# A change to a kernel

A Trainium2 kernel in raw Bass. Each change is traced through the code before it is run; then its result is given, and at the end why.

## The inputs

From the reference program:

~~~python
D_MODEL = 1024
BATCH = 1
SEQ = 256
DEPTH = 4
N_MIXERS = 3
N_CONV_LAYERS = (DEPTH + 2) // 3
N_POOL_LAYERS = (DEPTH + 1) // 3
N_ATTN_LAYERS = DEPTH // 3
CONV_WIDTH = 3
POOL_WINDOWS = (2, 4, 8, 16)
N_POOL_GROUPS = len(POOL_WINDOWS)
POOL_GROUP_CH = D_MODEL // N_POOL_GROUPS
HEAD_DIM = 128
N_HEADS = D_MODEL // (2 * HEAD_DIM)
Q_BLOCK = 128
NUM_BUCKETS = 32
MAX_DISTANCE = 128
D_FF = ((8 * D_MODEL // 3 + 255) // 256) * 256
EPS = 1e-6
DEPTH_2 = 2
D_MIX = D_MODEL
ATT_HEAD_DIM = 64
ATT_WIDTH = D_MIX // 2
ATT_HEADS = ATT_WIDTH // ATT_HEAD_DIM
DILATED_GROUPS = ((128, 1), (512, 4), (2048, 16))
ROPE_THETA = 500000.0
ROPE_DIM = ATT_HEAD_DIM // 4
MLSTM_WIDTH = D_MIX - ATT_WIDTH
MLSTM_HEADS = 4
MLSTM_HEAD_DIM = MLSTM_WIDTH // MLSTM_HEADS
MLSTM_CHUNK = 64
CONV_WIDTH_2 = 5
N_GATES = 4
IN_WIDTH = 3 * ATT_WIDTH + 4 * MLSTM_WIDTH + N_GATES * MLSTM_HEADS
D_FF_2 = ((8 * D_MODEL // 3 + 127) // 128) * 128
N_NORMS = 6
NORM_EPS = 1e-6
NEG_BIG = -1e30
def setup_inputs(seed=0):
    out = dict(first_inputs(seed))
    for name, value in second_inputs(seed + 1).items():
        if name != "x":
            out[name + "_2"] = value
    return out
def setup_inputs(seed=0):
    import zlib
    import numpy as np
    out = dict(_drawn_inputs(seed))
    spreads = {}
    factors = {'conv_b_2': 8.0}
    for name, (base, spread) in spreads.items():
        noise = np.random.default_rng([zlib.crc32(name.encode()), seed]).standard_normal(out[name].shape)
        drawn = base * np.exp(spread * noise) if base else spread * noise
        out[name] = __import__('jax').numpy.asarray(drawn.astype(out[name].dtype))
    for name, factor in factors.items():
        out[name] = (out[name] * factor).astype(out[name].dtype)
    return out
~~~

## The kernel

This version passes the check below. Parts that the changes do not touch are left out, as marked.

~~~python
from contextlib import ExitStack
import numpy as np
import concourse.bass as bass
from concourse import mybir
F32 = mybir.dt.float32
F32R = mybir.dt.float32r
ALU = mybir.AluOpType
ACT = mybir.ActivationFunctionType
AX = mybir.AxisListType
P = 128
S = 256
H = S // P
D = 1024
KC = D // P
FF = 2816
W = 256
UNIT = KC * W
# ... lines 18 to 27 stand in the diff
CONV_ROWS = 48
CONV2_ROWS = 80
SMALL = 144
def shape_tables():
# ... lines 32 to 62 left out
    for g, w in enumerate((2, 4, 8, 16)):
        lo, hi = np.maximum(tt - w // 2, 0), np.minimum(tt + w - 1 - w // 2, S - 1)
# ... lines 65 to 74 left out
    at, cols, parts = {}, 0, []
    for name, a in t.items():
        a = np.asarray(a, np.float32).reshape(P, -1)
        at[name] = (cols, a.shape[1])
# ... lines 79 to 81 left out
COUNT = {"conv": 16, "ffn": 3 * FFN_STEPS, "pool": 1, "attn": 16, "mix": 18}
# ... lines 83 to 95 left out
    for n, kind in enumerate(kinds):
        st = {"kind": kind, "n": n, "u0": u0, "half": n >= 8 and kind == "ffn"}
# ... lines 98 to 104 left out
class Seen:
    def __init__(self):
        self.n = {}
    def next(self, sem, k=1):
        self.n[sem.name] = self.n.get(sem.name, 0) + k
        return self.n[sem.name]
    def skip(self, sem, k):
        self.n[sem.name] = self.n.get(sem.name, 0) + k
    def now(self, sem):
        return self.n.get(sem.name, 0)
def build(nc, a, tab_at, tables, out, only=None):
# ... lines 116 to 121 left out
    def chunks(ap):
        return ap.rearrange("(c p) n -> p c n", p=P)
# ... lines 124 to 134 left out
    with ctx:
        def sb(name, shape, dt=F32, scope=ctx):
            return scope.enter_context(nc.sbuf_tensor(name, shape, dt))
        def sem(name):
            return ctx.enter_context(nc.semaphore(name))
        with ExitStack() as g:
            raw = [sb(f"raw{i}", [P, UNIT], scope=g) for i in range(LO_RING)]
        w_lo = [sb(f"w_lo{i}", [P, UNIT], F32R) for i in range(LO_RING)]
# ... lines 143 to 150 stand in the diff
        ident = sb("ident", [P, P])
        small = sb("small", [P, SMALL])
# ... lines 153 to 155 left out
        rstd = sb("rstd", [P, 8])
        with ExitStack() as g:
            rows_a = sb("rows_a", [P, P], scope=g)
            rows_b = sb("rows_b", [16, P], scope=g)
        with ExitStack() as g:
            h_hi = [sb(f"h_hi{i}", [P, 2, S], F32R, g) for i in range(2)]
            h_lo = [sb(f"h_lo{i}", [P, 2, S], F32R, g) for i in range(2)]
            gate = sb("gate", [P, 2, S], scope=g)
            h_full = sb("h_full", [P, 2, S], scope=g)
            u_pad = sb("u_pad", [P, 2, S + 2], scope=g)
            conv_a = sb("conv_a", [P, 2, S], scope=g)
            conv_b = sb("conv_b", [P, 2, S], scope=g)
# ... lines 168 to 173 stand in the diff
            windows = sb("windows", [P, H, 4, S], scope=g)
            pool_scale = sb("pool_scale", [P, D], scope=g)
# ... lines 176 to 244 left out
        prod = h_full
        cell = Y[:, :, 0:512]
        cell_sq = Y[:, :, 512:D]
        psum = ctx.enter_context(nc.psum_tensor("psum", [P, 8, 512], F32))
        def bank(b):
            return psum[:, b, :]
        def pair(b):
            return psum[:, b, :].rearrange("p (c n) -> p c n", c=2)
        def acc(h):
            return psum[:, 2 * h:2 * h + 2, :].rearrange("p b n -> p (b n)")
        raw_loaded = [sem(f"raw_loaded{i}") for i in range(LO_RING)]
        hi_ready = sem("hi_ready")
        lo_ready = sem("lo_ready")
        unit_used = sem("unit_used")
# ... lines 259 to 267 left out
        xn_ready = sem("xn_ready")
        xnT_done = sem("xnT_done")
# ... lines 270 to 276 stand in the diff
        full_ready = sem("full_ready")
        hh_ready = sem("hh_ready")
        h_ready = sem("h_ready")
        acc_done = sem("acc_done")
# ... lines 281 to 320 left out
        cell_scaled = sem("cell_scaled")
        stored = sem("stored")
# ... lines 323 to 332 stand in the diff
                sp.dma_start(X[:, h, :], a["x"][0, h * P:(h + 1) * P, :]).then_inc(x_loaded[h], 16)
            def load_rows(dst, source):
                sp.dma_start(dst, source).then_inc(conv_rows_loaded, 16)
            load_x(0)
            load(0, chunks(a["conv_w_in"][0])[:, :, D:D + W])
            sp.dma_start(ident[:], tables[:, tab_at["ident"][0]:tab_at["ident"][0] + P]).then_inc(ident_loaded, 16)
# ... lines 339 to 342 left out
            load_rows(rows_b[:], a["conv_b_2"].rearrange("l (k p) -> (l k) p", p=P))
            for st in stages:
# ... lines 345 to 368 stand in the diff
                    for i in range(D // W):
                        for part in (1, 2, 0):
                            c0 = part * D + i * W
# ... lines 372 to 381 stand in the diff
                    w_in, w_out = chunks(a["attn_w_qkv"][0]), a["attn_w_o"][0]
                    for i, (part, c) in enumerate(ATTN_UNITS):
                        c0 = ATTN_PARTS[part] + c * W
# ... lines 385 to 387 left out
                else:
                    w_in, w_out = chunks(a["mix_w_in_2"][st["layer"]]), a["mix_w_out_2"][st["layer"]]
                    for i, (part, c) in enumerate(MIX_UNITS):
                        c0 = MIX_PARTS[part] + c * W
# ... lines 392 to 394 left out
            for h in range(H):
                sp.wait_ge(x_ready, 2 * H * (len(stages) - 1) + 2 * (h + 1))
                sp.dma_start(out[0, h * P:(h + 1) * P, :], X[:, h, :]).then_inc(stored, 16)
            sp.wait_ge(stored, 16 * H)
        @block.tensor
        def _(pe):
            seen = Seen()
            def three(dst, l_hi, l_lo, r_hi, r_lo, first, last, loose=False):
# ... lines 403 to 423 stand in the diff
            def feature_half(u, b, c):
                hi, lo = unit_there(u, KC)
                cols = slice(c * P, (c + 1) * P)
                for k in range(KC):
                    mm = three(pair(b)[:, c, :], hi[:, k, cols], lo[:, k, cols],
                               xT_hi[:, k, :], xT_lo[:, k, :], k == 0, k == KC - 1)
                return mm
            def token_unit(u, b):
# ... lines 432 to 452 stand in the diff
                    for k in range(2):
                        mm = three(bank(2 * h + half), x_hi[:, k, rows], x_lo[:, k, rows],
                                   hi[:, k, cols], lo[:, k, cols], first and k == 0, last and k == 1,
                                   loose=True)
# ... lines 457 to 518 stand in the diff
                near = P - 8
                for g in range(4):
# ... lines 521 to 526 left out
                hi, lo = unit_there(u, KC)
                for h in range(H):
                    rows = slice(h * P, (h + 1) * P)
                    for g in range(4):
                        if h == 0:
                            pe.wait_ge(xt_ready, seen.next(xt_ready))
# ... lines 533 to 539 left out
            def attn(u):
# ... lines 541 to 591 left out
                xs = [(xT_hi[:, 2 * j:2 * j + 2, :], xT_lo[:, 2 * j:2 * j + 2, :]) for j in range(4)]
# ... lines 593 to 610 left out
            def mix(u):
# ... lines 612 to 716 left out
                def head_out(hd):
# ... lines 718 to 724 left out
                    r0 = 64 * (hd % 2)
# ... lines 726 to 760 left out
                xs = [(xT_hi[:, 2 * j:2 * j + 2, :], xT_lo[:, 2 * j:2 * j + 2, :]) for j in range(4)]
# ... lines 762 to 764 left out
                out_half(u + 14, *xs[0], 1, True, False).then_inc(unit_used, 1)
                pe.wait_ge(xt_ready, seen.next(xt_ready, 2))
                out_unit(u + 15, *xs[1], False)
                pe.wait_ge(xn_ready, seen.next(xn_ready))
# ... lines 769 to 775 left out
                pe.wait_ge(xt_ready, seen.next(xt_ready, 2))
                last_units(u + 16, xs[2:])
                for s, k in ((in_read, 14), (rope_done, 4), (at_ready, 8), (head_ready, 3), (num_read, 8),
                             (dec_ready, 1), (lg_read, 1)):
                    seen.skip(s, k)
# ... lines 781 to 788 stand in the diff
                    pe.wait_ge(bias_loaded, seen.next(bias_loaded, 16 * 2))
                    pe.matmul(bank(7)[0:4, :], relb[:], hot[:], start=True, stop=True).then_inc(start_done, 1)
                if st is not stages[-1] and stages[st["n"] + 1]["kind"] != "pool":
# ... lines 792 to 795 left out
        def _(act):
            seen = Seen()
            cursor = [0]
# ... lines 799 to 817 stand in the diff
            def square_sum(source, col):
                if squares_written[0]:
                    act.wait_ge(ss_ready, squares_written[0])
                squares_written[0] += 1
                act.activation(squares[:, 0:source.shape[1]], source, ACT.Square, scale=1.0 / 32,
                               accum_out=ssum[:, col:col + 1]).then_inc(ss_ready, 1)
            def transposed(h):
# ... lines 825 to 873 stand in the diff
                    act.wait_ge(xnT_done, seen.next(xnT_done))
                    copy(xT_hi[:, 2 * g:2 * g + 2, :], pair(4 + g)).then_inc(xt_hi, 1)
                if st is not stages[-1]:
# ... lines 877 to 936 left out
            def mix(st):
# ... lines 938 to 1031 left out
                for b in range(2):
                    act.wait_ge(xnT_done, seen.next(xnT_done))
                    copy(xT_hi[:, 4 + 2 * b:6 + 2 * b, :], pair(6 + b)).then_inc(xt_hi, 1)
# ... lines 1035 to 1045 left out
            transposed(1)
            if len(stages) > 1:
                load_gain(gain_pre, stages[1], 0, gain_pre_loaded)
# ... lines 1049 to 1058 stand in the diff
                            continue
                        if (h, b) == (1, 1):
                            result_of(end - 1)
# ... lines 1062 to 1073 stand in the diff
                        transposed(1)
                        if new is not stages[-1]:
                            load_gain(gain_pre, stages[new["n"] + 1], 0, gain_pre_loaded)
        @block.vector
        def _(dve):
            seen = Seen()
            cursor = [0]
            def link(ins):
                ins.then_inc(dve_step, 1)
# ... lines 1083 to 1152 stand in the diff
                    frm = other if to is dst else dst
                    for c in range(2):
                        tap = taps(t, k0 + c)
# ... lines 1156 to 1158 left out
                        else:
                            ins = dve.scalar_tensor_tensor(out=to[:, c, :], in0=x, scalar=tap, in1=frm[:, c, :],
# ... lines 1161 to 1164 left out
            def conv(st):
                u = st["u0"]
                c0 = (st["layer"] // 3) * 3 * KC
                def taps(t, k):
# ... lines 1169 to 1188 stand in the diff
                for g in range(4):
                    dve.wait_ge(xt_hi, seen.next(xt_hi))
                    c = slice(2 * g, 2 * g + 2)
                    dve.tensor_tensor(xT_lo[:, c, :], pair(4 + g), f32(xT_hi[:, c, :]),
                                      ALU.subtract).then_inc(xt_ready, 1)
            def attn(st):
# ... lines 1195 to 1198 left out
                dve.tensor_tensor_reduce(lam_prod2[:], lam_in[:, 2, :], lam_in[:, 3, :], 1.0, 0.0,
                                         ALU.mult, ALU.add, lam[:, 1:2]).then_inc(lam_dot, 1)
# ... lines 1201 to 1204 left out
                def logits(p):
# ... lines 1206 to 1209 left out
                    ins = dve.tensor_tensor(b[:], pair(6 + p % 2), bias[:, p // 2, :, :], ALU.add)
# ... lines 1211 to 1263 left out
            def mix(st):
                u = st["u0"]
                c0 = CONV_ROWS + st["layer"] * 5 * KC
# ... lines 1267 to 1420 left out
                for h in range(H):
                    ins = dve.tensor_tensor(out_gate[:, h, :], out_gate[:, h, :], cell_gain[:], ALU.mult)
                link(ins)
                dve.wait_ge(cell_scaled, seen.next(cell_scaled))
                for h in range(H):
                    for hd in range(4):
                        c = slice(hd * P, (hd + 1) * P)
                        ins = dve.scalar_tensor_tensor(out=cell[:, h, c], in0=cell[:, h, c],
# ... lines 1429 to 1441 left out
            for h in range(H):
                dve.wait_ge(x_loaded[h], seen.next(x_loaded[h], 16))
                normed_rows(h)
                if h == 0:
                    advance(1)
# ... lines 1447 to 1458 stand in the diff
                    for b in range(2):
                        c = slice(b * 512, (b + 1) * 512)
                        if st["kind"] == "pool":
                            if (h, b) == (1, 1):
                                result_of(end - 1)
                            else:
                                dve.wait_ge(acc_done, 3 * st["n"] + 2 * h + b + 1)
                            dve.tensor_tensor(Y[:, h, c], bank(2 * h + b), pool_scale[:, c],
                                              ALU.mult).then_inc(y_ready, 1)
                            dve.wait_ge(y_ready, seen.next(y_ready))
                            seen.skip(ss_ready, 1)
                            ins = dve.tensor_tensor(pool_y[:, h, c], Y[:, h, c], gain_post[:, c], ALU.mult)
                        else:
                            dve.wait_ge(ss_ready, seen.next(ss_ready))
                            ins = dve.scalar_tensor_tensor(out=Y[:, h, c], in0=bank(2 * h + b),
# ... lines 1474 to 1481 stand in the diff
                    dve.wait_ge(rstd_ready, seen.next(rstd_ready))
                    scaled = pool_y if st["kind"] == "pool" else Y
                    for b in range(2):
                        c = slice(b * 512, (b + 1) * 512)
                        dve.scalar_tensor_tensor(out=X[:, h, c], in0=scaled[:, h, c], scalar=rstd[:, h:h + 1],
                                                 in1=X[:, h, c], op0=ALU.mult, op1=ALU.add).then_inc(x_ready, 1)
# ... lines 1488 to 1496 stand in the diff
            def link(ins):
                ins.then_inc(pool_step, 1)
                pool.wait_ge(pool_step, seen.next(pool_step))
# ... lines 1500 to 1513 left out
            def load(dst, source):
                pool.dma_start(dst, source).then_inc(mixer_loaded, 16)
            def table(name, rows=P):
                c0, n = tab_at[name]
# ... lines 1518 to 1527 left out
            def load_constants(st):
                kind, l = st["kind"], st["layer"]
# ... lines 1530 to 1604 left out
~~~

## The check

Each version is built for the chip and then run in the instruction-level simulator with its race detector on. The run must end, and the outputs must be finite and agree with the reference within bounds. A version can fail by a data race, a semaphore race, a deadlock, NaN or inf, wrong values, a read of memory that it has not written, or a refusal by the build. The simulator fills memory that was never written with NaN and refuses most reads of bytes that still belong to an earlier tile. The race detector takes semaphore waits and drains, with what follows from them, as order. Queue order serves between TensorE's matmuls and transposes, except in the row-tile case below; on another engine it does not order a compute instruction's write after an earlier compute instruction's read, whatever the distance. It also counts as data races, when nothing orders them, two engines on one PSUM bank and 32-partition quadrant, reads included; two matmuls from different row tiles of one tiling mode into one bank and quadrant; and two Pool instructions in which different Q7 cores both read or both write the same 16 partitions, the cores being counted from each operand's start partition. A wait on an engine's compute instruction covers its earlier compute instructions. Most reads of SBUF or PSUM bytes last written under another tensor's name are refused, padding included.

## Change 1, to the kernel above

~~~diff
--- before.py
+++ after.py
@@ -18,10 +18,9 @@
 EPS = 1e-6
 LO_RING = 6
 HI_RING = 4
+H_BUFFERS = 4
+CONV_FIRST = (0, 3, 7, 10)
 FFN_STEPS = FF // W
-LOOP_STEPS = 4
-TURNS = (FFN_STEPS - 3) // LOOP_STEPS
-TURN = 3 * LOOP_STEPS
 LAMBDA_INIT = 0.8 - 0.6 * float(np.exp(-0.3 * 2))
 BIG = 2.0 ** 99
 NB = 32
@@ -143,8 +142,8 @@
         w_hi = [sb(f"w_hi{i}", [P, UNIT], F32R) for i in range(HI_RING)]
         X = sb("X", [P, H, D])
         Y = sb("Y", [P, H, D])
-        xT_hi = sb("xT_hi", [P, KC, S], F32R)
-        xT_lo = sb("xT_lo", [P, KC, S], F32R)
+        xT = sb("xT", [P, KC, 2, S], F32R)
+        xT_hi, xT_lo = xT[:, :, 0, :], xT[:, :, 1, :]
         gain_post = sb("gain_post", [P, D])
         gain_pre = sb("gain_pre", [P, D])
         squares = sb("squares", [P, D])
@@ -168,6 +167,9 @@
             hot = sb("hot", [NB, 2 * S], scope=g)
             relb = sb("relb", [NB, 4], scope=g)
             bias_row = sb("bias_row", [4, 2 * S], scope=g)
+            sb("below_h", [P, 2560], scope=g)
+            h_hi += [sb(f"h_hi{i}", [P, 2, S], F32R, g) for i in range(2, H_BUFFERS)]
+            h_lo += [sb(f"h_lo{i}", [P, 2, S], F32R, g) for i in range(2, H_BUFFERS)]
         with ExitStack() as g:
             pool_y = sb("pool_y", [P, H, D], scope=g)
             sb("below_windows", [P, D], scope=g)
@@ -270,7 +272,11 @@
         xt_hi = sem("xt_hi")
         xt_ready = sem("xt_ready")
         in_read = sem("in_read")
+        gate_low = sem("gate_low")
+        gate_taken = sem("gate_taken")
         gate_ready = sem("gate_ready")
+        up_low = sem("up_low")
+        up_taken = sem("up_taken")
         prod_ready = sem("prod_ready")
         prodT_done = sem("prodT_done")
         u_ready = sem("u_ready")
@@ -323,10 +329,9 @@
         block = ctx.enter_context(nc.Block())
         @block.sync
         def _(sp):
-            def load(u, source, it=None):
+            def load(u, source):
                 if u >= LO_RING:
-                    v = u - LO_RING + 1
-                    sp.wait_ge(unit_used, v if it is None else it * TURN + v)
+                    sp.wait_ge(unit_used, u - LO_RING + 1)
                 dst = raw[u % LO_RING][:].rearrange("p (c n) -> p c n", c=source.shape[1])
                 sp.dma_start(dst, source).then_inc(raw_loaded[u % LO_RING], 16)
             def load_x(h):
@@ -345,24 +350,19 @@
                 u = st["u0"]
                 if st["kind"] == "ffn":
                     w_gate, w_up, w_down, up0 = ffn_sources(st)
-                    def block_in(u, i, it=None):
+                    def block_in(u, i):
                         for n, (w, c) in enumerate(((w_gate, 0), (w_up, up0))):
-                            c0 = c + i * W
-                            c0 = c0 if it is None else it * (LOOP_STEPS * W) + c0
-                            load(u + n, w[:, :, bass.ds(c0, W)], it)
-                    def block_out(u, i, it=None):
-                        r0 = i * W if it is None else it * (LOOP_STEPS * W) + i * W
-                        load(u, chunks(w_down[bass.ds(r0, W), :]), it)
+                            load(u + n, w[:, :, c + i * W:c + (i + 1) * W])
+                    def block_out(u, i):
+                        load(u, chunks(w_down[i * W:(i + 1) * W, :]))
                     block_in(u, 0)
                     block_in(u + 2, 1)
-                    block_out(u + 4, 0)
-                    with sp.Fori(0, TURNS) as it:
-                        for b in range(LOOP_STEPS):
-                            block_in(u + 5 + 3 * b, 2 + b, it)
-                            block_out(u + 7 + 3 * b, 1 + b, it)
-                    block_in(u + 29, FFN_STEPS - 1)
-                    block_out(u + 31, FFN_STEPS - 2)
-                    block_out(u + 32, FFN_STEPS - 1)
+                    for i in range(2, FFN_STEPS):
+                        block_in(u + 3 * i - 2, i)
+                        if i < FFN_STEPS - 1:
+                            block_out(u + 3 * i, i - 2)
+                    for n in range(3):
+                        block_out(u + 30 + n, FFN_STEPS - 3 + n)
                 elif st["kind"] == "conv":
                     ia = st["layer"] // 3
                     w_in, w_out = chunks(a["conv_w_in"][ia]), a["conv_w_out"][ia]
@@ -372,10 +372,11 @@
                             if u:
                                 load(u, w_in[:, :, c0:c0 + W])
                             u += 1
-                        if i:
-                            load(u, chunks(w_out[(i - 1) * W:i * W, :]))
+                        if i == 1:
+                            load(u, chunks(w_out[0:W, :]))
                             u += 1
-                    load(u, chunks(w_out[D - W:, :]))
+                    for i in range(1, D // W):
+                        load(u + i - 1, chunks(w_out[i * W:(i + 1) * W, :]))
                 elif st["kind"] == "pool":
                     load(u, chunks(a["pool_w"][0].rearrange("g c d -> (g c) d")))
                 elif st["kind"] == "attn":
@@ -403,21 +404,32 @@
                 pe.matmul(dst, l_hi, r_hi, start=first, stop=False, skip_group_check=loose)
                 pe.matmul(dst, l_hi, r_lo, start=False, stop=False, skip_group_check=loose)
                 return pe.matmul(dst, l_lo, r_hi, start=False, stop=last, skip_group_check=loose)
-            def unit_there(u, k, it=None):
-                pe.wait_ge(lo_ready, u + 1 if it is None else it * TURN + (u + 1))
+            def unit_there(u, k):
+                pe.wait_ge(lo_ready, u + 1)
                 return [w.rearrange("p (k n) -> p k n", k=k) for w in (w_hi[u % HI_RING][:], w_lo[u % LO_RING][:])]
-            def feature_unit(u, b, it=None):
-                hi, lo = unit_there(u, KC, it)
+            def feature_unit(u, b):
+                hi, lo = unit_there(u, KC)
                 for c in range(2):
                     cols = slice(c * P, (c + 1) * P)
                     for k in range(KC):
                         mm = three(pair(b)[:, c, :], hi[:, k, cols], lo[:, k, cols],
                                    xT_hi[:, k, :], xT_lo[:, k, :], k == 0, k == KC - 1)
                 mm.then_inc(unit_used, 1)
-            def token_half(u, b, h):
+            def stacked_unit(u, b):
+                hi, lo = unit_there(u, KC)
+                for c in range(2):
+                    cols = slice(c * P, (c + 1) * P)
+                    for k in range(KC):
+                        pe.matmul(pair(b + c), hi[:, k, cols], xT[:, k, :, :], start=k == 0, stop=False)
+                        mm = pe.matmul(pair(b + c)[:, 0, :], lo[:, k, cols], xT_hi[:, k, :],
+                                       start=False, stop=k == KC - 1)
+                mm.then_inc(unit_used, 1)
+            def token_half(u, b, h, rows_come=False):
                 hi, lo = unit_there(u, KC)
                 rows = slice(h * P, (h + 1) * P)
                 for k in range(KC):
+                    if rows_come and k % 4 == 0:
+                        pe.wait_ge(xt_ready, seen.next(xt_ready))
                     mm = three(pair(b)[:, h, :], xT_hi[:, k, rows], xT_lo[:, k, rows],
                                hi[:, k, :], lo[:, k, :], k == 0, k == KC - 1)
                 return mm
@@ -432,21 +444,18 @@
                 token_half(u, b, 0)
                 token_half(u, b, 1).then_inc(unit_used, 1)
             def first_units(u, b):
-                pe.wait_ge(xt_ready, seen.next(xt_ready, 2))
-                token_half(u, b, 0)
+                token_half(u, b, 0, rows_come=True)
+                token_half(u + 1, b + 1, 0)
                 transpose_rows(1)
-                token_half(u + 1, b + 1, 0)
-                pe.wait_ge(xt_ready, seen.next(xt_ready, 2))
-                token_half(u, b, 1).then_inc(unit_used, 1)
+                token_half(u, b, 1, rows_come=True).then_inc(unit_used, 1)
                 token_half(u + 1, b + 1, 1).then_inc(unit_used, 1)
-            def product_columns():
-                pe.wait_ge(prod_ready, seen.next(prod_ready))
+            def product_columns(b):
                 for c in range(2):
                     for h in range(H):
-                        mm = pe.transpose(pair(4)[:, c, h * P:(h + 1) * P], prod[:, h, c * P:(c + 1) * P], ident[:])
+                        mm = pe.transpose(pair(b)[:, c, h * P:(h + 1) * P], prod[:, h, c * P:(c + 1) * P], ident[:])
                 mm.then_inc(prodT_done, 1)
-            def out_half(u, x_hi, x_lo, h, first, last, it=None):
-                hi, lo = unit_there(u, 2, it)
+            def out_half(u, x_hi, x_lo, h, first, last):
+                hi, lo = unit_there(u, 2)
                 rows = slice(h * P, (h + 1) * P)
                 for half in range(2):
                     cols = slice(half * 512, (half + 1) * 512)
@@ -457,62 +466,74 @@
                     if last and half == 0:
                         mm.then_inc(acc_done, 1)
                 return mm
-            def out_unit(u, x_hi, x_lo, first, it=None):
-                out_half(u, x_hi, x_lo, 0, first, False, it)
-                out_half(u, x_hi, x_lo, 1, first, False, it).then_inc(unit_used, 1)
-            def last_units(u, xs, before_last=None):
-                out_half(u, *xs[0], 0, False, False)
-                if before_last is not None:
-                    pe.wait_ge(before_last, seen.next(before_last))
-                out_half(u + 1, *xs[1], 0, False, True).then_inc(acc_done, 1)
-                out_half(u, *xs[0], 1, False, False).then_inc(unit_used, 1)
-                out_half(u + 1, *xs[1], 1, False, True).then_inc(unit_used, 1)
+            def out_unit(u, x_hi, x_lo, first):
+                out_half(u, x_hi, x_lo, 0, first, False)
+                out_half(u, x_hi, x_lo, 1, first, False).then_inc(unit_used, 1)
+            def last_units(u, xs, made=None):
+                last = len(xs) - 1
+                for h in range(H):
+                    for n, x in enumerate(xs):
+                        if made is not None and h == 0:
+                            pe.wait_ge(made, seen.next(made))
+                        mm = out_half(u + n, *x, h, False, n == last)
+                        if h == 1:
+                            mm.then_inc(unit_used, 1)
+                        elif n == last:
+                            mm.then_inc(acc_done, 1)
             def transpose_rows(h):
                 for b in range(2):
                     pe.wait_ge(xn_ready, seen.next(xn_ready))
                     for j in range(4):
                         k = 4 * b + j
-                        mm = pe.transpose(bank(4 + 2 * h + b)[:, j * P:(j + 1) * P],
+                        mm = pe.transpose(bank(2 * h + b)[:, j * P:(j + 1) * P],
                                           Y[:, h, k * P:(k + 1) * P], ident[:])
                     mm.then_inc(xnT_done, 1)
             def ffn(u):
-                base = seen.now(h_ready)
-                def step_in(u, i, it=None):
-                    for n in range(2):
-                        feature_unit(u + n, 4 + 2 * (i % 2) + n, it)
-                def step_out(u, i, it=None):
-                    pe.wait_ge(h_ready, base + i + 1 if it is None else it * LOOP_STEPS + (base + i + 1))
-                    out_unit(u, h_hi[i % 2], h_lo[i % 2], it is None and i == 0, it)
-                first_units(u, 4)
-                feature_unit(u + 2, 6)
-                product_columns()
-                feature_unit(u + 3, 7)
-                step_out(u + 4, 0)
-                with pe.Fori(0, TURNS) as it:
-                    for b in range(LOOP_STEPS):
-                        step_in(u + 5 + 3 * b, 2 + b, it)
-                        step_out(u + 7 + 3 * b, 1 + b, it)
-                step_in(u + 29, FFN_STEPS - 1)
-                seen.skip(h_ready, FFN_STEPS - 1)
-                pe.wait_ge(h_ready, seen.now(h_ready))
-                last_units(u + 31, ((h_hi[1], h_lo[1]), (h_hi[0], h_lo[0])), h_ready)
+                def step_in(u, i):
+                    if i > 2:
+                        pe.wait_ge(gate_taken, seen.next(gate_taken))
+                    stacked_unit(u, 6)
+                    if i == 2:
+                        pe.wait_ge(up_taken, seen.next(up_taken))
+                        product_columns(1)
+                    else:
+                        pe.wait_ge(up_taken, seen.next(up_taken))
+                    stacked_unit(u + 1, 4)
+                def step_out(u, i):
+                    pe.wait_ge(h_ready, seen.next(h_ready, 2 if i == 0 else 1))
+                    out_unit(u, h_hi[i % H_BUFFERS], h_lo[i % H_BUFFERS], i == 0)
+                for n, b in enumerate((6, 7, 4, 5)):
+                    if n == 3:
+                        transpose_rows(1)
+                    token_half(u + n, b, 0, rows_come=n == 0)
+                for n, b in enumerate((6, 7, 4, 5)):
+                    if n == 3:
+                        pe.wait_ge(gate_taken, seen.next(gate_taken))
+                        product_columns(0)
+                    token_half(u + n, b, 1, rows_come=n == 0).then_inc(unit_used, 1)
+                for i in range(2, FFN_STEPS):
+                    step_in(u + 3 * i - 2, i)
+                    if i < FFN_STEPS - 1:
+                        step_out(u + 3 * i, i - 2)
+                seen.skip(gate_taken, 1)
+                seen.skip(up_taken, 1)
+                seen.skip(h_ready, -1)
+                last_units(u + 30, [(h_hi[i % H_BUFFERS], h_lo[i % H_BUFFERS])
+                                    for i in range(FFN_STEPS - 3, FFN_STEPS)], h_ready)
             def conv(u):
                 first_units(u, 4)
                 feature_unit(u + 2, 6)
-                product_columns()
-                u += 3
+                pe.wait_ge(prod_ready, seen.next(prod_ready))
+                product_columns(4)
                 for i in range(1, D // W):
                     pe.wait_ge(u_ready, seen.next(u_ready))
                     for n in range(3):
-                        feature_unit(u + n, 4 + n if n < 2 else 6 + i % 2)
-                    u += 3
-                    if i < D // W - 1:
+                        feature_unit(u + CONV_FIRST[i] + n, 4 + n if n < 2 else 6 + i % 2)
+                    if i == 1:
                         pe.wait_ge(h_ready, seen.next(h_ready))
-                        out_unit(u, h_hi[(i - 1) % 2], h_lo[(i - 1) % 2], i == 1)
-                        u += 1
+                        out_unit(u + 6, h_hi[0], h_lo[0], True)
                 seen.skip(u_ready, 1)
-                pe.wait_ge(h_ready, seen.next(h_ready))
-                last_units(u, ((h_hi[0], h_lo[0]), (h_hi[1], h_lo[1])), h_ready)
+                last_units(u + 13, [(h_hi[i], h_lo[i]) for i in range(1, D // W)], h_ready)
             def pool(u):
                 pe.wait_ge(mixer_loaded, 16 * 2)
                 pe.wait_ge(xn_ready, seen.next(xn_ready, 4))
@@ -781,8 +802,8 @@
             pe.wait_ge(ident_loaded, seen.next(ident_loaded, 16))
             transpose_rows(0)
             pe.wait_ge(conv_rows_loaded, seen.next(conv_rows_loaded, 16 * 3))
-            pe.transpose(bank(0)[:, 0:P], rows_a[:], ident[:])
-            pe.transpose(bank(0)[:, P:P + 16], rows_b[:], ident[0:16, 0:16]).then_inc(start_done, 1)
+            pe.transpose(bank(7)[:, 0:P], rows_a[:], ident[:])
+            pe.transpose(bank(7)[:, P:P + 16], rows_b[:], ident[0:16, 0:16]).then_inc(start_done, 1)
             for st in stages:
                 {"ffn": ffn, "conv": conv, "pool": pool, "attn": attn, "mix": mix}[st["kind"]](st["u0"])
                 if st["n"] == 0:
@@ -799,19 +820,17 @@
             squares_written = [0]
             def copy(dst, source, **kw):
                 return act.activation(dst, source, ACT.Copy, **kw)
-            def split(u, it=None):
-                n = 16 * (u // LO_RING + 1)
-                act.wait_ge(raw_loaded[u % LO_RING], n if it is None else it * (16 * TURN // LO_RING) + n)
+            def split(u):
+                act.wait_ge(raw_loaded[u % LO_RING], 16 * (u // LO_RING + 1))
                 if u >= HI_RING:
-                    n = u - HI_RING + 1
-                    act.wait_ge(unit_used, n if it is None else it * TURN + n)
+                    act.wait_ge(unit_used, u - HI_RING + 1)
                 copy(w_hi[u % HI_RING][:], raw[u % LO_RING][:]).then_inc(hi_ready, 1)
             def advance(to):
                 while cursor[0] < min(to, total_units):
                     split(cursor[0])
                     cursor[0] += 1
-            def result_of(u, it=None):
-                act.wait_ge(unit_used, u + 1 if it is None else it * TURN + (u + 1))
+            def result_of(u):
+                act.wait_ge(unit_used, u + 1)
             def load_gain(dst, st, which, loaded):
                 g = norm_gain(st, which).rearrange("(a n) -> a n", a=1)
                 act.dma_start(dst[:], g.broadcast_to([P, D])).then_inc(loaded, 16)
@@ -825,49 +844,48 @@
                 for b in range(2):
                     act.wait_ge(xnT_done, seen.next(xnT_done))
                     copy(xT_hi[:, 4 * b:4 * b + 4, h * P:(h + 1) * P],
-                         bank(4 + 2 * h + b).rearrange("p (k n) -> p k n", k=4)).then_inc(xt_hi, 1)
+                         bank(2 * h + b).rearrange("p (k n) -> p k n", k=4)).then_inc(xt_hi, 1)
             def ffn(st):
                 u = st["u0"]
-                b_full = seen.now(full_ready)
-                def step(i, it=None):
-                    if it is None:
-                        advance(u + 3 * i + 3)
-                    else:
-                        for n in range(3):
-                            split(u + 3 * i + n, it)
-                    result_of(u + max(3 * i - 1, 0), it)
-                    act.activation(gate[:], pair(4 + 2 * (i % 2)), ACT.Silu).then_inc(gate_ready, 1)
-                    if i == FFN_STEPS - 1:
-                        advance(u + 34)
-                    if i == 0:
-                        advance(u + 5)
-                        act.wait_ge(prodT_done, seen.next(prodT_done))
-                        copy(h_hi[0][:], pair(4)).then_inc(hh_ready, 1)
-                    else:
-                        act.wait_ge(full_ready, b_full + i if it is None else it * LOOP_STEPS + (b_full + i))
-                        copy(h_hi[i % 2][:], h_full[:]).then_inc(hh_ready, 1)
-                step(0)
-                step(1)
-                with act.Fori(0, TURNS) as it:
-                    for b in range(LOOP_STEPS):
-                        step(2 + b, it)
-                cursor[0] += 3 * (FFN_STEPS - 3)
-                step(FFN_STEPS - 1)
-                seen.skip(full_ready, FFN_STEPS - 1)
+                advance(u + 4)
+                for i, b in ((0, 6), (1, 4)):
+                    result_of(u + 2 * i)
+                    act.activation(gate[:], pair(b), ACT.Silu).then_inc(gate_ready, 1)
+                    advance(u + 2 * i + 5)
+                    act.wait_ge(prodT_done, seen.next(prodT_done))
+                    copy(h_hi[i][:], pair(i)).then_inc(hh_ready, 1)
+                    advance(u + 2 * i + 6)
+                for i in range(2, FFN_STEPS):
+                    g = u + 3 * i - 2
+                    result_of(g)
+                    copy(gate[:], psum[:, 6:8, S:2 * S]).then_inc(gate_low, 1)
+                    advance(g + 5)
+                    act.wait_ge(gate_taken, seen.next(gate_taken, 2 if i == 2 else 1))
+                    act.activation(gate[:], gate[:], ACT.Silu).then_inc(gate_ready, 1)
+                    result_of(g + 1)
+                    act.wait_ge(h_ready, seen.next(h_ready, 2 if i == 2 else 1))
+                    copy(h_full[:], psum[:, 4:6, S:2 * S]).then_inc(up_low, 1)
+                    advance(g + 6)
+                    act.wait_ge(full_ready, seen.next(full_ready))
+                    copy(h_hi[i % H_BUFFERS][:], h_full[:]).then_inc(hh_ready, 1)
+                    if i < FFN_STEPS - 1:
+                        advance(g + 7)
+                seen.skip(h_ready, 1)
             def conv(st):
                 u = st["u0"]
                 seen.skip(pads_ready, 1)
                 for i in range(D // W):
-                    first = u + max(4 * i - 1, 0)
-                    advance(u + 4 * i + 3)
+                    first = u + CONV_FIRST[i]
+                    advance(first + 3)
                     result_of(first)
                     copy(gate[:], pair(4)).then_inc(gate_ready, 1)
-                    advance(min(u + 4 * i + 5, u + COUNT["conv"]))
+                    advance(first + 5)
                     if i == 0:
                         act.wait_ge(prodT_done, seen.next(prodT_done))
                         copy(u_pad[:, :, 1:1 + S], pair(4)).then_inc(u_ready, 1)
                     act.wait_ge(full_ready, seen.next(full_ready))
-                    copy(h_hi[i % 2][:], h_full[:]).then_inc(hh_ready, 1)
+                    copy(h_hi[i][:], h_full[:]).then_inc(hh_ready, 1)
+                seen.skip(h_ready, D // W)
             def pool(st):
                 advance(st["u0"] + 3)
                 for g in range(4):
@@ -1049,10 +1067,12 @@
             for st in stages:
                 {"ffn": ffn, "conv": conv, "pool": pool, "attn": attn, "mix": mix}[st["kind"]](st)
                 end = st["u0"] + COUNT[st["kind"]]
-                advance(end + 2)
+                advance(end + 1)
                 new = None if st is stages[-1] else stages[st["n"] + 1]
                 for h in range(H):
                     for b in range(2):
+                        if (h, b) == (1, 1) and new is not None and new["kind"] != "pool":
+                            transposed(0)
                         if st["kind"] == "pool":
                             act.wait_ge(y_ready, seen.next(y_ready))
                             square_sum(Y[:, h, b * 512:(b + 1) * 512], h + 4 * b)
@@ -1062,12 +1082,13 @@
                         else:
                             act.wait_ge(acc_done, 3 * st["n"] + 2 * h + b + 1)
                         square_sum(bank(2 * h + b), h + 4 * b)
+                    if h == 1:
+                        advance(end + 3)
                     if new is not None:
-                        if h == 1 and new["kind"] != "pool":
-                            transposed(0)
                         for b in range(2):
                             act.wait_ge(x_ready, seen.next(x_ready))
                             square_sum(X[:, h, b * 512:(b + 1) * 512], 2 + h + 4 * b)
+                    advance(end + 2 if h == 0 else end + 4)
                 if new is not None:
                     load_gain(gain_post, new, 1, gain_post_loaded)
                     if new["kind"] != "pool":
@@ -1083,70 +1104,60 @@
                 dve.wait_ge(dve_step, seen.next(dve_step))
             def f32(ap):
                 return ap.bitcast(F32)
-            def split(u, it=None):
-                dve.wait_ge(hi_ready, u + 1 if it is None else it * TURN + (u + 1))
+            def split(u):
+                dve.wait_ge(hi_ready, u + 1)
                 dve.tensor_tensor(w_lo[u % LO_RING][:], raw[u % LO_RING][:], f32(w_hi[u % HI_RING][:]),
                                   ALU.subtract).then_inc(lo_ready, 1)
             def advance(to):
                 while cursor[0] < min(to, total_units):
                     split(cursor[0])
                     cursor[0] += 1
-            def result_of(u, it=None):
-                dve.wait_ge(unit_used, u + 1 if it is None else it * TURN + (u + 1))
+            def result_of(u):
+                dve.wait_ge(unit_used, u + 1)
             def normed_rows(h):
                 if h == 0:
                     dve.wait_ge(gain_pre_loaded, seen.next(gain_pre_loaded, 16))
-                link(dve.tensor_tensor(Y[:, h, :], X[:, h, :], gain_pre[:], ALU.mult))
                 dve.wait_ge(rstd_ready, seen.next(rstd_ready))
                 for b in range(2):
                     c = slice(b * 512, (b + 1) * 512)
-                    dve.tensor_scalar(Y[:, h, c], Y[:, h, c], rstd[:, 2 + h:3 + h], None,
-                                      ALU.mult).then_inc(xn_ready, 1)
+                    dve.scalar_tensor_tensor(out=Y[:, h, c], in0=X[:, h, c], scalar=rstd[:, 2 + h:3 + h],
+                                             in1=gain_pre[:, c], op0=ALU.mult, op1=ALU.mult).then_inc(xn_ready, 1)
             def transposed(h):
                 for b in range(2):
                     dve.wait_ge(xt_hi, seen.next(xt_hi))
                     cols = slice(h * P, (h + 1) * P)
                     dve.tensor_tensor(xT_lo[:, 4 * b:4 * b + 4, cols],
-                                      bank(4 + 2 * h + b).rearrange("p (k n) -> p k n", k=4),
+                                      bank(2 * h + b).rearrange("p (k n) -> p k n", k=4),
                                       f32(xT_hi[:, 4 * b:4 * b + 4, cols]), ALU.subtract).then_inc(xt_ready, 1)
-            def low_of_h(i, v=None):
-                if v is None:
-                    dve.wait_ge(hh_ready, seen.next(hh_ready))
-                else:
-                    dve.wait_ge(hh_ready, v)
-                dve.tensor_tensor(h_lo[i % 2][:], h_full[:], f32(h_hi[i % 2][:]), ALU.subtract).then_inc(h_ready, 1)
+            def low_of_h(i, source):
+                dve.wait_ge(hh_ready, seen.next(hh_ready))
+                i %= H_BUFFERS
+                dve.tensor_tensor(h_lo[i][:], source, f32(h_hi[i][:]), ALU.subtract).then_inc(h_ready, 1)
             def ffn(st):
                 u = st["u0"]
-                b_gate, b_hh = (seen.now(s) for s in (gate_ready, hh_ready))
-                def step(i, it=None):
-                    if it is None:
-                        advance(u + 3 * i + 3)
-                    else:
-                        for n in range(3):
-                            split(u + 3 * i + n, it)
-                    def at(v):
-                        return v if it is None else it * LOOP_STEPS + v
-                    if i == FFN_STEPS - 1:
-                        advance(u + 34)
-                    dve.wait_ge(gate_ready, at(b_gate + i + 1))
-                    result_of(u + max(3 * i, 1), it)
-                    if i == 0:
-                        dve.tensor_tensor(prod[:], gate[:], pair(5), ALU.mult).then_inc(prod_ready, 1)
-                        advance(u + 5)
-                        dve.wait_ge(hh_ready, b_hh + 1)
-                        dve.tensor_tensor(h_lo[0][:], pair(4), f32(h_hi[0][:]), ALU.subtract).then_inc(h_ready, 1)
-                    else:
-                        dve.tensor_tensor(h_full[:], gate[:], pair(5 + 2 * (i % 2)), ALU.mult).then_inc(full_ready, 1)
-                        low_of_h(i, at(b_hh + i + 1))
-                step(0)
-                step(1)
-                with dve.Fori(0, TURNS) as it:
-                    for b in range(LOOP_STEPS):
-                        step(2 + b, it)
-                cursor[0] += 3 * (FFN_STEPS - 3)
-                step(FFN_STEPS - 1)
-                seen.skip(gate_ready, FFN_STEPS)
-                seen.skip(hh_ready, FFN_STEPS)
+                advance(u + 4)
+                for i, (b, taken) in enumerate(((7, gate_taken), (5, up_taken))):
+                    dve.wait_ge(gate_ready, seen.next(gate_ready))
+                    result_of(u + 2 * i + 1)
+                    dve.tensor_tensor(prod[:], gate[:], pair(b), ALU.mult).then_inc(taken, 1)
+                    seen.skip(taken, 1)
+                    advance(u + 2 * i + 5)
+                    low_of_h(i, pair(i))
+                    advance(u + 2 * i + 6)
+                for i in range(2, FFN_STEPS):
+                    g = u + 3 * i - 2
+                    dve.wait_ge(gate_low, seen.next(gate_low))
+                    dve.tensor_tensor(gate[:], psum[:, 6:8, 0:S], gate[:], ALU.add).then_inc(gate_taken, 1)
+                    advance(g + 5)
+                    dve.wait_ge(up_low, seen.next(up_low))
+                    dve.tensor_tensor(h_full[:], psum[:, 4:6, 0:S], h_full[:], ALU.add).then_inc(up_taken, 1)
+                    dve.wait_ge(up_taken, seen.next(up_taken))
+                    dve.wait_ge(gate_ready, seen.next(gate_ready))
+                    dve.tensor_tensor(h_full[:], h_full[:], gate[:], ALU.mult).then_inc(full_ready, 1)
+                    advance(g + 6)
+                    low_of_h(i, h_full[:])
+                    if i < FFN_STEPS - 1:
+                        advance(g + 7)
             def depthwise(dst, other, source, taps, width, k0, t0=0):
                 for t in range(t0, width):
                     to = dst if (width - 1 - t) % 2 == 0 else other
@@ -1169,20 +1180,21 @@
                     return small[:, c0 + t * KC + k:c0 + t * KC + k + 1]
                 dve.wait_ge(pads_ready, seen.next(pads_ready))
                 for i in range(D // W):
-                    advance(u + 4 * i + 3)
+                    first = u + CONV_FIRST[i]
+                    advance(first + 3)
                     dve.wait_ge(gate_ready, seen.next(gate_ready))
-                    result_of(u + (4 * i if i else 1))
+                    result_of(first + 1)
                     if i == 0:
                         dve.tensor_tensor(prod[:], gate[:], pair(5), ALU.mult).then_inc(prod_ready, 1)
-                        advance(u + 5)
+                        advance(first + 5)
                     else:
                         dve.tensor_tensor(u_pad[:, :, 1:1 + S], gate[:], pair(5), ALU.mult).then_inc(u_ready, 1)
                     dve.wait_ge(u_ready, seen.next(u_ready))
                     link(depthwise(conv_a, conv_b, u_pad, taps, 3, 2 * i))
-                    advance(min(u + 4 * i + 5, u + COUNT["conv"]))
-                    result_of(u + (4 * i + 1 if i else 2))
+                    advance(first + 5)
+                    result_of(first + 2)
                     dve.tensor_tensor(h_full[:], conv_a[:], pair(6 + i % 2), ALU.mult).then_inc(full_ready, 1)
-                    low_of_h(i)
+                    low_of_h(i, h_full[:])
             def pool(st):
                 advance(st["u0"] + 3)
                 dve.wait_ge(mixer_loaded, seen.next(mixer_loaded, 16 * 2))
@@ -1447,12 +1459,12 @@
                     transposed(0)
             advance(2)
             dve.wait_ge(start_done, seen.next(start_done))
-            link(dve.tensor_copy(small[:], bank(0)[:, 0:SMALL]))
+            link(dve.tensor_copy(small[:], bank(7)[:, 0:SMALL]))
             transposed(1)
             for st in stages:
                 {"ffn": ffn, "conv": conv, "pool": pool, "attn": attn, "mix": mix}[st["kind"]](st)
                 end = st["u0"] + COUNT[st["kind"]]
-                advance(end + 2)
+                advance(end + 1)
                 new = None if st is stages[-1] else stages[st["n"] + 1]
                 dve.wait_ge(gain_post_loaded, seen.next(gain_post_loaded, 16))
                 for h in range(H):
@@ -1474,8 +1486,8 @@
                                                            scalar=0.5 if st["half"] else 1.0,
                                                            in1=gain_post[:, c], op0=ALU.mult, op1=ALU.mult)
                     link(ins)
-                    if h == 1 and new is not None and new["kind"] != "pool":
-                        transposed(0)
+                    if h == 1:
+                        advance(end + 3)
                     if h == 1 and st["n"] == 0:
                         dve.wait_ge(start_done, seen.next(start_done))
                         dve.tensor_copy(bias_row[:], bank(7)[0:4, :]).then_inc(bias_copied, 1)
@@ -1488,9 +1500,13 @@
                     dve.wait_ge(x_ready, seen.next(x_ready, 2))
                     if new is not None:
                         seen.skip(ss_ready, 2)
+                        if h == 1:
+                            advance(end + 4)
                         normed_rows(h)
-                if new is not None and new["kind"] != "pool":
-                    transposed(1)
+                        if new["kind"] != "pool":
+                            transposed(h)
+                    if h == 0:
+                        advance(end + 2)
         @block.gpsimd
         def _(pool):
             seen = Seen()
~~~

### Trace

1. Hunks in order.
- Constants: `H_BUFFERS = 4`, `CONV_FIRST`; the loop constants go.
- `xT` is one buffer [P, 8, 2, 256], with `xT_hi` and `xT_lo` as views.
- Two more `h_hi` and `h_lo` each, above a pad of 2560 columns.
- Semaphores `gate_low`, `gate_taken`, `up_low`, `up_taken`.
- sync: FFN and conv loads unrolled and reordered.
- PE: `stacked_unit`; new `first_units`, `last_units`, `ffn`, `conv`; `transpose_rows` moves from banks 4..7 to 0..3; the start transposes move from bank 0 to bank 7.
- ACT and DVE: matching `ffn`, `conv`, `transposed`; `normed_rows` fused; the stage tail splits units one at a time, and DVE runs `transposed(0)` inside the h = 0 trip.

2. Do the unit numbers agree? FFN_STEPS = 11. Steps 0 and 1 load u..u+3. Trip i loads u+3i-2 and u+3i-1, then output i-2 at u+3i: i=2 gives 4, 5, 6; i=6 gives 16, 17, 18; i=10 gives 28, 29. Outputs 8, 9, 10 are u+30..32. PE uses the same numbers, 33 in all. Conv gives 0-2, 3-5, 6, 7-9, 10-12, then 13-15, 16 in all, matching `CONV_FIRST` and `last_units(u + 13`. Closed.

3. Do the FFN counts balance? `gate_taken` gets 1 from step 0 and 9 from trips 2..10, so 10. PE waits for 1, then 2..9 in trips 3..10, and skips 1. ACT waits for 2 at i=2 and reaches 10. `up_taken` gets 10; PE waits 9 times and skips 1. `h_ready` gets 11; PE takes 2 and then 7 for outputs 0..7, reaching 9, steps back to 8, and `last_units` waits for 9, 10, 11. ACT reaches 10 and skips 1. Conv gives `h_ready` 4; PE takes 1 + 3. Closed by these sums.

4. Can the prologue deadlock? Units u..u+3 fill the four hi slots and are released only in their h = 1 halves. Splitting u+4 needs `unit_used` at u+1, which PE posts after its first h = 1 half. `product_columns(0)` waits for `gate_taken`, which needs units u and u+1 only. At i=2 PE needs split u+4, issued by ACT in `advance(u + 2 * i + 5)` before its wait on `prodT_done`. Then up_taken = 1 needs u+2 and u+3, both already issued. No cycle.

5. Stacked results: `pe.matmul(pair(b + c), hi[:, k, cols], xT[:, k, :, :]` writes 512 columns, one bank: hi·x_hi in 0..255 and hi·x_lo in 256..511. The lo·x_hi matmul adds into 0..255. ACT copies `psum[:, 6:8, S:2 * S]`, and DVE then adds `psum[:, 6:8, 0:S]`, one PSUM input each. All three terms are present. The upper half never gets a `stop`; the Trainium skill says `last_mm` has no observable effect on hardware, but how the group check takes it is not printed.

6. Is reuse inside the FFN ordered? DVE reads banks 6 and 7 after `gate_low`, and PE's next write waits for `gate_taken`. Banks 4 and 5 do the same through `up_low` and `up_taken`. ACT overwrites `h_full` only after `h_ready` of the last step. `h_hi[0]` is rewritten at i=4 after `result_of(g + 1)`, u+11; PE read it for u+6 earlier. Banks 0 and 1 hold the product columns until DVE posts h_ready = 2, and the first output matmul waits for 2. All close.

7. Is the new placement of the two extra h buffers safe? Conv's scope puts them at about column 8200 (4612 + 1028 + 2560). The attention and mix scopes that share those bytes are left out, so this is not settled. The fused norm reads `X`, `rstd` and `gain_pre`; the `rstd_ready` wait, the earlier `x_ready` wait and, for `gain_pre`, the `gain_pre_loaded` wait cover them.

8. Tail of a stage: DVE does `normed_rows(0)` and `transposed(0)` in trip h = 0, then trip h = 1. PE's `transpose_rows(0)` rewrites banks 0 and 1, read before by ACT under `ss_ready` and by DVE before `xn_ready`. Banks 2 and 3 wait for the third and fourth `xn_ready`. ACT puts `transposed(0)` between its two h = 1 square sums, and it needs only h = 0 results. Ordered and free of a cycle.

9. Bank 7 has another reader. At the end of stage 0 PE issues `pe.matmul(bank(7)[0:4, :], relb[:], hot[:]` with `start_done`. DVE reads it in trip h = 1: `dve.tensor_copy(bias_row[:], bank(7)[0:4, :])`. What holds PE's next write of bank 7 back? Stage 1's first units are numbered 16 up. An FFN there starts `for n, b in enumerate((6, 7, 4, 5))`: the h = 0 half of u+1 goes to bank 7 before `transpose_rows(1)`.

10. That write's waits by hand. For n=0: two `xt_ready` from DVE's `transposed(0)`, trip h = 0, and lo_ready ≥ 17 from `advance(end + 1)`. For n=1: lo_ready ≥ 18 from `advance(end + 2)`, the last line of trip h = 0. Neither comes after DVE's bias copy, which stands in trip h = 1 behind two PSUM reads, a `link` and `advance(end + 3)`. Before the change bank 7 was next written by `transpose_rows(1)` (4 + 2 + 1), whose `xn_ready` comes from `normed_rows(1)`, after the copy. That cover is gone.

11. Does another path order them? `start_done` runs PE to DVE only. The copy posts `bias_copied`; no printed PE line waits on it, and the four lines after PE's stage `if` are left out. The stage list is also left out, but `COUNT`, the depth order and the FFN opening after conv point to an FFN as stage 1. ACT's `transposed(0)` sits ahead of the copy too. So DVE may read partitions 0..3 of bank 7 while PE writes all 128 partitions of it. The Trainium skill's PSUM page makes that a collision on bank and quadrant; in the other order the matmul overwrites the bias as well.

12. Start of the kernel: `small` is now copied from bank 7. Conv's first write there is i=1's third unit, after `u_ready`, which DVE posts after the copy. Closed.

13. Ranking: the unordered pair on bank 7 at the boundary between stage 0 and stage 1 comes first and does not depend on timing for a detector that goes by waits. The unstopped half bank and the unseen overlays remain weaker doubts. The expected outcome is a data race between the bias copy and the first half of unit u+1, unless an omitted PE line waits for `bias_copied`.

Verdict before the run: it fails with a data race (chance of passing: 22 in 100).

### Result

The version deadlocked.

~~~text
DeadlockException: Deadlock detected!
simulate(): machine quiescent with 47 timeline(s) still parked — deadlock:
  core 0 I-14888: parked on SemWait { wait: SyncWait { sync_type: semaphore, id: 143, ant_name: Some("y_ready"), wait_mode: sem_ge_imm, wait_value: Some(3), wait_reg: None }, receive_overhead_ns: 4 }
  core 0 I-165: parked on SemWait { wait: SyncWait { sync_type: semaphore, id: 108, ant_name: Some("unit_used"), wait_mode: sem_ge_imm, wait_value: Some(51), wait_reg: None }, receive_overhead_ns: 0 }
  core 0 I-17548: parked on SemWait { wait: SyncWait { sync_type: semaphore, id: 121, ant_name: Some("xt_hi"), wait_mode: sem_ge_imm, wait_value: Some(13), wait_reg: None }, receive_overhead_ns: 7 }
  core 0 I-20119: parked on SemWait { wait: SyncWait { sync_type: semaphore, id: 116, ant_name: Some("ss_ready"), wait_mode: sem_ge_imm, wait_value: Some(23), wait_reg: None }, receive_overhead_ns: 35 }
[cut]
~~~

## Trying a fix

The message, cut after four waits, shows a ring between ACT and DVE at the end of the pool stage. `xt_hi` has 4 increments from the start, 4 before the first FFN and 4 inside pool, so value 13 is DVE's first wait in `transposed(0)`, which the change put into trip h = 0. `y_ready` value 3 is ACT's wait at (h, b) = (1, 0). DVE posts it only in trip h = 1. ACT copies rows 0, which gives `xt_hi` 13, only at (1, 1), behind that wait. The sync wait for `unit_used` 51 (load of unit 56) follows from unit 50 never running; `ss_ready` 23 is likely the left-out norm code. After a pool stage ACT must copy rows 0 before (1, 0); other stages wait there for `acc_done` and may stay. The bias copy has a related slip from the moved trip (steps 9 to 11): it must precede the split of unit 17.

~~~diff
--- before.py
+++ after.py
@@ -1072,5 +1072,5 @@
                 for h in range(H):
                     for b in range(2):
-                        if (h, b) == (1, 1) and new is not None and new["kind"] != "pool":
+                        if (h, b) == (1, 0 if st["kind"] == "pool" else 1) and new is not None and new["kind"] != "pool":
                             transposed(0)
                         if st["kind"] == "pool":
@@ -1489,7 +1489,4 @@
                     if h == 1:
                         advance(end + 3)
-                    if h == 1 and st["n"] == 0:
-                        dve.wait_ge(start_done, seen.next(start_done))
-                        dve.tensor_copy(bias_row[:], bank(7)[0:4, :]).then_inc(bias_copied, 1)
                     dve.wait_ge(rstd_ready, seen.next(rstd_ready))
                     scaled = pool_y if st["kind"] == "pool" else Y
@@ -1506,4 +1503,7 @@
                         if new["kind"] != "pool":
                             transposed(h)
+                    if h == 0 and st["n"] == 0:
+                        dve.wait_ge(start_done, seen.next(start_done))
+                        dve.tensor_copy(bias_row[:], bank(7)[0:4, :]).then_inc(bias_copied, 1)
                     if h == 0:
                         advance(end + 2)
~~~

After pool, ACT now waits only for PE's transposes of rows 0, which need DVE's trip h = 0, so `xt_hi` 13 and then `y_ready` 3 can arrive. All counts stay. The bias copy now precedes `lo_ready` 18, which PE's first write to bank 7 needs; its `start_done` likely precedes PE's already required transposes. The unseen attention and mix overlays and later stages remain the risks, since the run ended before them. Chance of passing: 66 in 100.

The patched version passed the check.

The run confirms that the cycle is gone; the patched version was not run on a chip. Hunk 1 cures it and keeps the earlier transposes. Hunks 2 and 3 add order that no run shows to be needed: "it must precede the split of unit 17" guesses that no left-out line orders the pair, and no run tested these hunks alone. They give up the bias copy's later place. DVE's `transposed(0)` could instead return to trip h = 1 after pool.

## Why change 1 failed

Two engines deadlock when each waits for a post that stands behind the other's wait in its own queue. Before the change both sides had `transposed(0)` in trip h = 1: DVE behind its posts of `y_ready`, ACT behind its second square sum. The rule comes from the code's wait graph, and the Trainium skill calls ScalarE and VectorE queues strict FIFO, so a chip would hang too (not run).

The trace in hindsight. Step 8 went wrong: "it needs only h = 0 results. Ordered and free of a cycle." It checked what ACT's `transposed(0)` consumes, not what stands before it in ACT's queue. The printed branch `if st["kind"] == "pool":` with `act.wait_ge(y_ready, ...)`, beside DVE's `.then_inc(y_ready, 1)` in the same tail, would have shown it. Step 8 never walked the tail for a pool stage.

Step 12 names the wrong poster: the first `u_ready`, the one PE waits for at i=1, is posted by ACT, in `copy(u_pad[:, :, 1:1 + S], pair(4)).then_inc(u_ready, 1)`. Its conclusion holds all the same, because PE waits before that for `prod_ready`, which DVE posts after the copy of `small`.

Steps 9 to 11 and 13 rested the verdict on a bank 7 race that depends on left-out lines. The failing run got past the stage 0 boundary and ended in a deadlock, and the patched version moves the copy, so no run bears the race out. Step 13 ranked it first and left the cycle out. Step 5's doubt about the missing `stop` stands unchanged in the patched version and did no harm there.

To carry over. When a handshake moves earlier on one engine, check every wait that precedes the partner's half on the other engine, once for each kind of stage sharing that tail.
